# A change to a kernel

A Trainium2 kernel in raw Bass. Each change is traced through the code before it is run; then its result is given, and at the end why.

## The inputs

From the reference program:

~~~python
D_MODEL = 1024
BATCH = 1
SEQ = 512
DEPTH = 2
GRID_W = 64
CTX_LEN = 256
N_MIXERS = 2
EPS = 1e-6
NEG_INF = -1e30
GLA_HEADS = 4
GLA_DK = D_MODEL // 2
GLA_DV = D_MODEL
GLA_HK = GLA_DK // GLA_HEADS
GLA_HV = GLA_DV // GLA_HEADS
GLA_GATE_RANK = 16
GLA_GATE_NORM = 16.0
GLA_CHUNK = 64
GLA_IN = 2 * GLA_DK + 2 * GLA_DV + 2 * GLA_GATE_RANK
SWA_HEADS = 16
SWA_KV_HEADS = 2
SWA_HD = 64
SWA_WINDOW = 128
SWA_BLOCK = 128
SWA_Q = SWA_HEADS * SWA_HD
SWA_KV = SWA_KV_HEADS * SWA_HD
SWA_QKV = SWA_Q + 2 * SWA_KV
ROPE_THETA = 10000.0
FFN_HIDDEN = ((8 * D_MODEL + 3 * 256 - 1) // (3 * 256)) * 256
kernel_name = "hybrid_gla_swa_sink_prefix_dit"
f32 = jnp.float32
_drawn_inputs = setup_inputs
def setup_inputs(seed: int = 0) -> dict:
    key = jax.random.key(seed)
    ks = jax.random.split(key, 20)
    n_gla = (DEPTH + 1) // 2
    n_swa = DEPTH // 2
    D = D_MODEL
    def nrm(k, shape, s):
        return jax.random.normal(k, shape, f32) * s
    return {
        "x": nrm(ks[0], (BATCH, SEQ, D), 1.0),
        "c": nrm(ks[1], (BATCH, D), 1.0),
        "ctx": nrm(ks[2], (BATCH, CTX_LEN, D), 1.0),
        "c_ctx": nrm(ks[3], (D,), 1.0),
        "w_ada": nrm(ks[4], (DEPTH, D, 6 * D), 0.5 * D ** -0.5),
        "b_ada": nrm(ks[5], (DEPTH, 6 * D), 0.01),
        "norm_mix": 1.0 + nrm(ks[6], (DEPTH, D), 0.02),
        "norm_ffn": 1.0 + nrm(ks[7], (DEPTH, D), 0.02),
        "gla_w_in": nrm(ks[8], (n_gla, D, GLA_IN), D ** -0.5),
        "gla_w_gate_up": nrm(ks[9], (n_gla, 2, GLA_GATE_RANK, GLA_DK), GLA_GATE_RANK ** -0.5),
        "gla_b_gate_up": nrm(ks[10], (n_gla, 2, GLA_DK), 0.1),
        "gla_w_o": nrm(ks[11], (n_gla, GLA_DV, D), GLA_DV ** -0.5),
        "gla_o_norm": 1.0 + nrm(ks[12], (n_gla, GLA_HV), 0.02),
        "swa_w_qkv": nrm(ks[13], (n_swa, D, SWA_QKV), D ** -0.5),
        "swa_b_qkv": nrm(ks[14], (n_swa, SWA_QKV), 0.01),
        "swa_w_o": nrm(ks[15], (n_swa, SWA_Q, D), SWA_Q ** -0.5),
        "swa_sinks": nrm(ks[16], (n_swa, SWA_HEADS), 0.5),
        "ffn_w_in": nrm(ks[17], (DEPTH, D, 2 * FFN_HIDDEN), D ** -0.5),
        "ffn_w_out": nrm(ks[18], (DEPTH, FFN_HIDDEN, D), FFN_HIDDEN ** -0.5),
        "norm_final": 1.0 + nrm(ks[19], (D,), 0.02),
    }
def setup_inputs(seed=0):
    import zlib
    import numpy as np
    out = dict(_drawn_inputs(seed))
    spreads = {}
    factors = {'b_ada': 3.748,
     'norm_mix': 6.835,
     'norm_ffn': 6.624,
     'gla_b_gate_up': 6.378,
     'gla_o_norm': 8.0,
     'swa_b_qkv': 37.402,
     'swa_sinks': 8.0,
     'norm_final': 8.071}
    for name, (base, spread) in spreads.items():
        noise = np.random.default_rng([zlib.crc32(name.encode()), seed]).standard_normal(out[name].shape)
        drawn = base * np.exp(spread * noise) if base else spread * noise
        out[name] = __import__('jax').numpy.asarray(drawn.astype(out[name].dtype))
    for name, factor in factors.items():
        out[name] = (out[name] * factor).astype(out[name].dtype)
    return out
~~~

## The kernel

This version passes the check below. Parts that the changes do not touch are left out, as marked.

~~~python
import concourse.bass as bass
import numpy as np
from concourse import mybir
from concourse.alu_op_type import AluOpType as ALU
F32 = mybir.dt.float32
F32R = mybir.dt.float32r
BF16 = mybir.dt.bfloat16
I32 = mybir.dt.int32
U8 = mybir.dt.uint8
ACT = mybir.ActivationFunctionType
AX = mybir.AxisListType
P = 128
D = 1024
DC = D // P
LX, LC = 512, 256
T = LC + LX
TILES = T // P
CTX, LAT = (0, LC), (LC, T)
# ... lines 19 to 22 left out
GH, GK, GV = 4, 128, 256
# ... lines 24 to 27 left out
SH, HD, WB = 16, 64, 128
NB = LX // WB
NEG = -1e30
QK0, V0, R0, GO0, F0 = 0, 4, 8, 12, 16
FFN_SLABS = FC + 4 * len(PARTS)
KV0 = F0 + FFN_SLABS
# ... lines 34 to 36 left out
N_SLABS = F1 + FFN_SLABS
N_UNITS = 2 * 6 * D // 256 - 8
V_BADA, V_NMIX, V_NFFN, V_NFIN, V_BG, V_ON, V_BQ, V_C, V_CC = 0, 96, 112, 128, 136, 144, 146, 156, 164
NVEC = 172
def trunk(nc, x, c, ctx_in, c_ctx, w_ada, b_ada, norm_mix, norm_ffn, gla_w_in, gla_w_gate_up, gla_b_gate_up,
# ... lines 42 to 46 left out
    def at(name, offset, shape, dt=F32):
        size = int(np.prod(shape[1:])) * {F32: 4, F32R: 4, I32: 4, BF16: 2, U8: 1}[dt]
        assert base + offset + size <= nc.sbuf_usable_end, name
        return nc.alloc_sbuf_tensor_at(name, shape, dt, offset=base + offset)
    ROW = T * 4
    xT = at("xT", 0, [P, DC, T])
    H = DC * ROW
# ... lines 54 to 58 left out
    y_fin = at("y_fin", H, [P, DC, LX])
# ... lines 60 to 66 left out
    A = ADA + SLAB
# ... lines 68 to 73 left out
    q_st = at("q_st", A, [P, SH, LX], F32R)
    k_st = at("k_st", A + SH * LX * 4, [P, 2, 2, T], F32R)
    v_tok = at("v_tok", A + SH * LX * 4 + 4 * ROW, [P, TILES, P])
    y_out = at("y_out", A, [P, 4, D])
    TM = A + 2 * DC * ROW
    tmp = [at(f"tmp{j}", TM + j * ROW, [P, T]) for j in range(4)]
    sq = [at(f"sq{j}", TM + (4 + j) * ROW, [P, T]) for j in range(2)]
    ssq = at("ssq", TM + 6 * ROW, [P, T])
    dgl = at("dgl", TM + 7 * ROW, [P, TILES, P])
# ... lines 83 to 92 left out
    kend2 = at("kend2", TM + 6 * ROW, [P, 2, T])
    r_act = at("r_act", TM + 8 * ROW, [P, 2, T])
    S = at("S", TM + 10 * ROW, [P, 2, 2, GV])
    A_f = at("A_f", TM + 10 * ROW + 4096, [P, 3, P])
    A_b = at("A_b", TM + 10 * ROW + 5632, [P, 3, P])
    g_low = at("g_low", TM + 10 * ROW + 7168, [48, T])
    g_up = at("g_up", TM + 10 * ROW + 10240, [48, GH * GK])
    g_w = at("g_w", TM, [P, DC, P])
    g_wlo = at("g_wlo", TM, [P, DC, P], F32R)
# ... lines 102 to 107 stand in the diff
    sinT = at("sinT", TM + 35456, [P, LX])
    vT = at("vT", TM + 37504, [P, T])
    dgp = at("dgp", TM + 40576, [P, 2, P])
    ident_b = at("ident_b", TM + 41600, [P, P], BF16)
    m_prev = at("m_prev", TM + 41856, [P, P], BF16)
    m_next = at("m_next", TM + 42112, [P, P], BF16)
    off = [TM + 43008]
# ... lines 115 to 118 left out
    ident = small("ident", [P, P])
# ... lines 120 to 123 left out
    vec = small("vec", [P, NVEC])
    mods = small("mods", [P, 96, 2])
    cT = small("cT", [P, DC, 2])
    cT4 = small("cT4", [P, DC, 4], F32R)
    u_row = small("u_row", [4, 256])
    sel = small("sel", [4, 2])
    amul = small("amul", [P, DC, 2])
    std = small("std", [P, TILES])
    rstd = small("rstd", [P, TILES])
# ... lines 133 to 139 left out
    ps = nc.alloc_psum_tensor("ps", [P, 8 * 512], F32)
    def bank(b, lo=0, n=512):
        return ps[:, b * 512 + lo:b * 512 + lo + n]
    S67 = bank(6, 256, T)
    def sem(name):
        return nc.alloc_semaphore(name)
    in_vec, in_x, in_ada, in_gw, in_cos = sem("in_vec"), sem("in_x"), [sem(f"in_ada{j}") for j in range(8)], sem("in_gw"), sem("in_cos")
    in_w = [sem("in_w0"), sem("in_w1")]
    in_unit, out_done = sem("in_unit"), sem("out_done")
    whi_ok, wlo_ok, slab_done = sem("whi_ok"), sem("wlo_ok"), sem("slab_done")
    out_free = [sem("out_free0"), sem("out_free1")]
    ada_done, row_ok, turned, mod_ok = sem("ada_done"), sem("row_ok"), sem("turned"), sem("mod_ok")
    pre_done, pre_ok, uhi_ok, ulo_ok, c4h_ok, c4_ok, band_ok = (sem(s) for s in (
        "pre_done", "pre_ok", "uhi_ok", "ulo_ok", "c4h_ok", "c4_ok", "band_ok"))
    const_ok, resets_ok, vtp_done, vec_ok, c_ok, xt_done = sem("const_ok"), sem("resets_ok"), sem("vtp_done"), sem("vec_ok"), sem("c_ok"), sem("xt_done")
    x_ok, sq_ok, sum_ok, ssq_ok = sem("x_ok"), sem("sq_ok"), sem("sum_ok"), sem("ssq_ok")
    ss_done, std_ok, rs_ok, dg_ok, bc_done = sem("ss_done"), sem("std_ok"), sem("rs_ok"), sem("dg_ok"), sem("bc_done")
    amul_ok, t_ok, hh_ok, h_ok = sem("amul_ok"), sem("t_ok"), sem("hh_ok"), sem("h_ok")
    sg_ok, ah_ok, a_ok = sem("sg_ok"), sem("ah_ok"), sem("a_ok")
    gw_ok, gwh_ok, gwl_ok, gl_done, gl_ok = sem("gw_ok"), sem("gwh_ok"), sem("gwl_ok"), sem("gl_done"), sem("gl_ok")
    z_done, za_ok, ze_ok, zl_ok, zm_ok, ls_ok, cs_ok = (sem(s) for s in ("z_done", "za_ok", "ze_ok", "zl_ok", "zm_ok", "ls_ok", "cs_ok"))
    e1_ok, e2_ok, e3_ok, d3_ok, qd_ok, ke_ok, ki_ok = (sem(s) for s in ("e1_ok", "e2_ok", "e3_ok", "d3_ok", "qd_ok", "ke_ok", "ki_ok"))
    kt_done, kk_ok, a_done, am_ok, as_ok = (sem(s) for s in ("kt_done", "kk_ok", "a_done", "am_ok", "as_ok"))
    kv_done, s_ok, inter_done, core_done = (sem(s) for s in ("kv_done", "s_ok", "inter_done", "core_done"))
    osq_ok, f1_ok, f2_ok, goh_ok, go_ok = (sem(s) for s in ("osq_ok", "f1_ok", "f2_ok", "goh_ok", "go_ok"))
    y_ok, sw_ok, yc_ok, yr_ok, qh_ok, ql_ok, vb_ok, vt_done, vt_ok = (sem(s) for s in (
        "y_ok", "sw_ok", "yc_ok", "yr_ok", "qh_ok", "ql_ok", "vb_ok", "vt_done", "vt_ok"))
# ... lines 167 to 180 stand in the diff
        return ap.rearrange("p (m o) -> p m o", o=1).to_broadcast([ap.shape[0], ap.shape[1], n])
    def seg(b0, chunk, s):
        if chunk == 0:
            return ps[:, b0 * 512 + 256 + s[0]:b0 * 512 + 256 + s[1]]
        return bank(b0, 0, LC) if s == CTX else bank(b0 + 2)
# ... lines 186 to 192 left out
    def _(sp):
        def load_slab(n, i, pieces, kc=8):
            if n >= 2:
                sp.wait_ge(slab_done, n - 1 + 2 * i)
            for dst, src in pieces(n % 2):
                sp.dma_start(dst, src).then_inc(in_w[n % 2], 16)
# ... lines 199 to 211 left out
        def load_unit(a, i=0):
            if a == 0:
                sp.wait_ge(pre_done, 8)
            else:
                sp.wait_ge(ada_done, a + i)
# ... lines 217 to 219 left out
        with nc.allow_non_contiguous_dma(reason="small vectors"):
            sp.dma_start(vec_a[:, :], b_ada.rearrange("l (e p) -> (l e) p", p=P)).then_inc(in_vec, 16)
            r = 0
            for src in (norm_mix.rearrange("l (e p) -> (l e) p", p=P), norm_ffn.rearrange("l (e p) -> (l e) p", p=P),
# ... lines 224 to 228 left out
                sp.dma_start(vec_b[r:r + m, :], src).then_inc(in_vec, 16)
                r += m
            sp.dma_start(sinks[:, :], swa_sinks).then_inc(in_vec, 16)
        sp.dma_start(x_in[:, 0:2, :], ctx_in[0].rearrange("(a p) d -> p a d", p=P)).then_inc(in_x, 16)
        sp.dma_start(x_in[:, 2:TILES, :], x[0].rearrange("(a p) d -> p a d", p=P)).then_inc(in_x, 16)
# ... lines 234 to 236 left out
        for n in range(R0 + 4):
            load_slab(n, 0, cols(gla_w_in[0], n * 256))
            load_unit(n)
            if n == 2:
                sp.wait_ge(gw_ok, 1)
                with nc.allow_non_contiguous_dma(reason="16 gate columns"):
                    for g in range(2):
# ... lines 244 to 246 left out
                        sp.dma_start(g_up[32 * g:32 * g + RANK, :], gla_w_gate_up[0, g]).then_inc(in_gw, 16)
# ... lines 248 to 265 left out
        ffn(0, F0)
        sp.dma_start(cosT[:, :], rope_cos).then_inc(in_cos, 16)
        sp.dma_start(sinT[:, :], rope_sin).then_inc(in_cos, 16)
        load_slab(KV0, 0, cols(swa_w_qkv[0], 1024))
        for n in range(Q0, Q0 + 4):
            load_slab(n, 0, cols(swa_w_qkv[0], (n - Q0) * 256))
        for n in range(SO0, F1):
            load_slab(n, 0, cols(swa_w_o[0], (n - SO0) * 256))
# ... lines 274 to 279 stand in the diff
    def _(pool):
        ready = [0]
# ... lines 282 to 286 left out
        step(pool.memset(ident[:, :], 0.0))
        step(pool.affine_select(out=ident[:, :], in_=ident[:, :], compare_op=ALU.not_equal, fill=1.0, base=0,
# ... lines 289 to 301 left out
        pool.wait_ge(z_done, 2 * GH)
        pool.tensor_copy(ident_b[:, :], ident[:, :]).then_inc(band_ok, 1)
        done = 1
        for m, sgn in ((m_prev, 1), (m_next, -1)):
            pool.memset(m[:, :], 0.0).then_inc(band_ok, 1)
            pool.wait_ge(band_ok, done + 1)
# ... lines 308 to 313 stand in the diff
            return pe.matmul(o, w, r, start=start, stop=stop, skip_group_check=skip)
        def slab(n, i, rhs, segs, kc=8, before={}, k_wait=None, turns=None):
# ... lines 316 to 318 left out
            if n in FREE_BEFORE:
                m = FREE_BEFORE[n]
                pe.wait_ge(out_free[m % 2], m // 2 + 1)
            if n >= 2:
                pe.wait_ge(out_free[s], n // 2 + i)
# ... lines 324 to 343 left out
            return (lambda s: go[:, k // 2, 0, k % 2, s[0]:s[1]]), (lambda s: go[:, k // 2, 1, k % 2, s[0]:s[1]])
        def so_in(k):
# ... lines 346 to 357 stand in the diff
                                  k == DC - 1 and w is ada_lo)
# ... lines 359 to 367 stand in the diff
            for t in tiles:
                last = mm(bank(6, 8 + t, 1), lane[:, t * P:(t + 1) * P], ones[:, 0:1], True, True)
            last.then_inc(ss_done, 1)
        def spread(m, tiles, diag):
            pe.wait_ge(dg_ok, m + 1)
            if 0 in tiles:
                mm(bank(6, 256, 256), ones[:, :], diag(0, 2), True, True)
            mm(bank(7), ones[:, :], diag(2, TILES), True, True).then_inc(bc_done, 1)
# ... lines 376 to 378 left out
        pe.transpose(bank(7, 96, NVEC - 96), vec_b[:, :], ident[0:NVEC - 96, 0:NVEC - 96]).then_inc(vtp_done, 1)
        pe.wait_ge(in_x, 32)
        for ch in range(DC):
            if ch >= 2:
                pe.wait_ge(x_ok, ch - 1)
# ... lines 384 to 389 left out
        pe.wait_ge(x_ok, DC - 1)
        for j in range(9):
# ... lines 392 to 397 left out
            if j > 0:
                pe.wait_ge(pre_ok, j)
                for e in range(2):
                    last = mm(bank(0, 4 * j - 4 + 2 * e, 2), pre_row[0:2, 256 * (j - 1) + e * P:256 * (j - 1) + (e + 1) * P],
                              sel[0:2, :], True, True)
        last.then_inc(turned, 1)
        stats_no = [0]
        def norm(tiles):
            m = stats_no[0]
            stats_no[0] += 1
            statistics(m, tiles)
            spread(m, tiles, lambda a, b: dgl[:, a:b, :])
        def h_wait(l, per):
# ... lines 411 to 416 stand in the diff
        pe.wait_ge(gwl_ok, 1)
        pe.wait_ge(row_ok, V0)
        for k in range(DC):
            for j, (w, r) in enumerate(((g_whi, h_hi), (g_whi, h_lo), (g_wlo, h_hi))):
                for sg in BOTH:
                    last = mm(S67[:, sg[0]:sg[1]], w[:, k, :], r[:, k, sg[0]:sg[1]], k == 0 and j == 0,
                              k == DC - 1 and j == 2)
        last.then_inc(gl_done, 1)
        for n in range(V0, V0 + 4):
            s, b0 = n % 2, slab_banks(n)
            pe.wait_ge(wlo_ok, n + 1)
            pe.wait_ge(out_free[s], n // 2)
# ... lines 429 to 440 left out
        def gate_pre(h, d):
            if h > 0:
                pe.wait_ge(f2_ok, 2 * h) if d == 0 else pe.wait_ge(f1_ok, h)
            if d == 0:
                pe.wait_ge(mod_ok, R0 + 1 + h)
            elif h == 0:
                pe.wait_ge(out_free[1], V0 // 2 + 2)
            b = 6 if d == 0 else 3
            for sg in BOTH:
                o = ps[:, b * 512 + 256 + sg[0]:b * 512 + 256 + sg[1]]
                last = mm(o, g_up[32 * d:32 * d + RANK, h * GK:(h + 1) * GK], g_low[32 * d:32 * d + RANK, sg[0]:sg[1]],
                          True, True)
            last.then_inc(z_done, 1)
# ... lines 454 to 460 stand in the diff
                last = pe.transpose(ps[:, f:f + P], tmp[2 + d][:, t * P:(t + 1) * P], ident[:, :])
# ... lines 462 to 466 left out
        def core(h):
            pe.wait_ge(ki_ok, 2 * h + 2)
# ... lines 469 to 474 stand in the diff
                        last = mm(bank(3 + 2 * r + d, (t % 3) * P, P), ki(h, d, a, b), qd(h, d, a, b), True, True)
# ... lines 476 to 487 left out
            pe.wait_ge(out_free[h % 2], (R0 + h) // 2 + 1)
# ... lines 489 to 529 left out
        for n in range(GO0, F0):
            slab(n, 0, go_in, BOTH, k_wait=(lambda k: pe.wait_ge(go_ok, k + 1)) if n == GO0 else None,
# ... lines 532 to 564 left out
        pe.wait_ge(mod_ok, F0 + 1)
# ... lines 566 to 568 left out
        slab(KV0, 0, h_in, BOTH, k_wait=h_wait(2, 2))
# ... lines 570 to 616 left out
        def weighted(u):
            b, g, par = u // 4, (u // 2) % 2, u % 2
            lo, hi = keys(b)
            tiles = [0, 1] + list(range(lo // P, hi // P))
# ... lines 621 to 628 left out
        pe.wait_ge(ql_ok, 17)
# ... lines 630 to 642 left out
        for n in range(SO0, F1):
            if n == SO0:
                pe.wait_ge(ex_ok, NS)
                pe.wait_ge(pa_ok, NS)
                pe.wait_ge(so_ok, 8)
# ... lines 648 to 663 stand in the diff
            s = n % 2
            act.wait_ge(in_w[s], 32 * (n // 2 + 1) + 32 * i)
            act.activation(w_hi[s][:, 0:kc, :], w_raw[s][:, 0:kc, :], ACT.Copy).then_inc(whi_ok, 1)
        def unit_split(a, i=0):
            act.wait_ge(in_unit, 16 * (a + 1) + i * 16)
# ... lines 669 to 675 stand in the diff
            act.wait_ge(x_ok, m + 1)
            if m >= 2:
                act.wait_ge(sum_ok, m - 1)
            act.activation(sq[ch % 2][:, a:T], xT[:, ch, a:T], ACT.Square).then_inc(sq_ok, 1)
        def deviation(m, n_elems, t0=0):
            act.wait_ge(ss_done, m + 1)
            act.activation(std[:, t0:TILES], bank(6, 8 + t0, TILES - t0), ACT.Sqrt, bias=eps_t[:, 0:1],
                           scale=1.0 / n_elems).then_inc(std_ok, 1)
        def modulate(l, segs, sh):
            for ch in range(DC):
                for s in segs:
                    m = H_BASE[l] + ch * len(segs) + segs.index(s)
                    act.wait_ge(t_ok, m + 1)
                    act.activation(h_hi[:, ch, s[0]:s[1]], tmp[ch % 2][:, s[0]:s[1]], ACT.Identity,
                                   bias=mods[:, sh + ch, int(s == CTX):int(s == CTX) + 1]).then_inc(hh_ok, 1)
# ... lines 691 to 693 left out
        act.activation(cT[:, :, 1], vec[:, V_CC:V_CC + 8], ACT.Silu).then_inc(c_ok, 1)
        act.wait_ge(c_ok, 1)
        act.activation(cT4[:, :, 0:2], cT[:, :, :], ACT.Copy).then_inc(c4h_ok, 1)
        for ch in range(DC):
            squares("pre", ch, 0)
        for j in range(8):
            act.wait_ge(pre_done, j + 1)
            act.activation(pre_row[:, 256 * j:256 * (j + 1)], ps[0:2, (4 + j % 4) * 512:(4 + j % 4) * 512 + 256], ACT.Copy)\
               .then_inc(pre_ok, 1)
        split(0)
        deviation(0, D)
        BOTH = (CTX, LAT)
# ... lines 706 to 711 stand in the diff
                for s in BOTH:
                    f = 2 * n + ch
                    last = act.activation(gla_q[:, f % 4, f // 4, s[0]:s[1]], seg(b0, ch, s), ACT.Copy)
            last.then_inc(out_free[n % 2], 1)
            unit_row(n)
        act.wait_ge(in_gw, 64)
        act.activation(g_whi[:, :, :], g_w[:, :, :], ACT.Copy).then_inc(gwh_ok, 1)
        act.wait_ge(gl_done, 1)
# ... lines 720 to 725 stand in the diff
                m = 2 * h + d
                b = 6 if d == 0 else 3
# ... lines 728 to 731 left out
                act.activation(tmp[d][:, :], ps[:, b * 512 + 256:b * 512 + 1024], ACT.Abs,
                               bias=vec[:, V_BG + 4 * d + h:V_BG + 4 * d + h + 1]).then_inc(za_ok, 1)
            for d in range(2):
                act.wait_ge(za_ok, 2 * h + d + 1)
                act.activation(tmp[d][:, :], tmp[d][:, :], ACT.Exp, scale=-1.0).then_inc(ze_ok, 1)
            for d in range(2):
                act.wait_ge(ze_ok, 2 * h + d + 1)
                act.activation(tmp[d][:, :], tmp[d][:, :], ACT.Ln, bias=ones[:, 0:1]).then_inc(zl_ok, 1)
            for d in range(2):
                act.wait_ge(cs_ok, 2 * h + d + 1)
                e1, e2 = ((qd_f[:, :], ki_f[:, :]), (kend2[:, 0, :], kend2[:, 1, :]))[d]
# ... lines 743 to 748 stand in the diff
        def keys_in(h, d):
            m = 2 * h + d
# ... lines 751 to 753 left out
            act.activation(kend[:, d, :, :].rearrange("p t n -> p (t n)"), ps[:, b * 512 + 256:b * 512 + 1024], ACT.Copy).then_inc(kk_ok, 1)
        def head_tail(h):
            deviation(1 + h, GV)
            for v in range(2):
                act.wait_ge(f2_ok, 2 * h + v + 1)
                act.activation(go[:, h, 0, v, :], tmp[1 + 2 * v][:, :], ACT.Copy).then_inc(goh_ok, 1)
        for h in range(GH):
            n = R0 + h
# ... lines 762 to 765 left out
            act.wait_ge(slab_done, n + 1)
            for ch in range(2):
# ... lines 768 to 774 stand in the diff
            for v in range(2):
                last = act.activation(tmp[v][:, :], ps[:, 3 * 512 + v * T:3 * 512 + (v + 1) * T], ACT.Square)
            last.then_inc(osq_ok, 1)
# ... lines 778 to 783 stand in the diff
        deviation(5, D)
        def ffn(l, n0, segs):
            a = segs[0][0]
            n, u = n0, l * FC
            def up(n, i, u, fu, kc):
                split(n + 1, i, kc)
                if has_unit(n):
                    unit_split(n, i * 2)
# ... lines 792 to 796 left out
                act.wait_ge(out_free[s], n // 2 + 1 + i)
                act.activation(a_hi[:, bass.ds(fu, 1), a:T].rearrange("p o t -> p (o t)"), tmp[2 + s][:, a:T], ACT.Copy).then_inc(ah_ok, 1)
# ... lines 799 to 801 left out
            for part, (f0, fc) in enumerate(PARTS):
# ... lines 803 to 811 left out
                if part < 2:
                    with act.Fori(0, 2) as i:
                        for e in range(2):
                            split(n + e + 1, i)
                            if has_unit(n):
                                unit_split(n + e, i * 2)
                                unit_row(n + e, i * 2)
                else:
                    for e in range(4):
                        if n + e + 1 < N_SLABS:
                            split(n + e + 1, 0, fc if e < 3 else 8)
                        for ch in range(2):
                            squares(f"ffn{l}", 2 * e + ch, a)
                n += 4
# ... lines 826 to 843 stand in the diff
        last.then_inc(vb_ok, 1)
        act.wait_ge(yr_ok, 1)
        for g in range(2):
# ... lines 847 to 864 stand in the diff
            u, hh = i // 4, i % 4
            nb = keys_n(u // 4) // P
            act.wait_ge(tb_done, i + 1)
            bk = 4 + (2 * i + 1) % 3
            act.activation(pT[:, u % 2, 3:nb, hh * P:(hh + 1) * P],
                           bank(bk, 0, (nb - 3) * P).rearrange("p (a q) -> p a q", q=P), ACT.Copy).then_inc(pb_ok, 1)
        def out_hi(v):
            b, g = v // 2, v % 2
            act.wait_ge(pv_done, 2 * v + 2)
            act.activation(so_hi[:, 4 * g:4 * g + 4, b * WB:(b + 1) * WB],
                           bank(7).rearrange("p (a q) -> p a q", q=P), ACT.Copy).then_inc(soh_ok, 1)
        for i in range(64):
# ... lines 877 to 880 left out
            act.activation(pr[i % 3][:, 0:nk + 1], ps[:, (i % 2) * 1024:(i % 2) * 1024 + nk + 1], ACT.Exp,
                           bias=neg_max[:, i % 4:i % 4 + 1], scale=HD ** -0.5, accum_out=den[:, i % 4:i % 4 + 1])\
# ... lines 883 to 892 left out
        for n in range(SO0, F1):
            split(n + 1)
            for ch in range(2):
                squares("swa", 2 * (n - SO0) + ch, LC)
        deviation(7, D, 2)
# ... lines 898 to 905 stand in the diff
            s = n % 2
            dve.wait_ge(whi_ok, n + 1 + 2 * i)
            dve.tensor_tensor(w_lo[s][:, 0:kc, :], w_raw[s][:, 0:kc, :], w_hi[s][:, 0:kc, :].bitcast(F32),
                              ALU.subtract).then_inc(wlo_ok, 1)
        def sum_square(stage, ch, a, last):
            m = X_BASE[stage] + ch
# ... lines 912 to 914 left out
            else:
                dve.wait_ge(sum_ok, m)
                dve.tensor_tensor(ssq[:, a:T], ssq[:, a:T], sq[ch % 2][:, a:T], ALU.add).then_inc(sum_ok, 1)
# ... lines 918 to 920 left out
        def diagonal(m, dst, t0=0):
            dve.wait_ge(std_ok, m + 1)
            dve.reciprocal(rstd[:, t0:TILES], std[:, t0:TILES]).then_inc(rs_ok, 1)
            dve.wait_ge(rs_ok, m + 1)
            idb = ident[:, :].rearrange("p (o n) -> p o n", o=1).to_broadcast([P, TILES - t0, P])
            dve.tensor_tensor(dst, idb, v3(rstd[:, t0:TILES], P), ALU.mult).then_inc(dg_ok, 1)
        def normalise(l, m, segs, sc, nw, sh):
            dve.scalar_tensor_tensor(amul[:, :, :], mods[:, sc:sc + 8, :], 1.0, v3(vec[:, nw:nw + 8], 2),
                                     ALU.add, ALU.mult).then_inc(amul_ok, 1)
            diagonal(m, dgl[:, 0 if len(segs) == 2 else 2:TILES, :], 0 if len(segs) == 2 else 2)
            dve.wait_ge(amul_ok, l + 1)
            dve.wait_ge(bc_done, m + 1)
            items = [(ch, s) for ch in range(DC) for s in segs]
            def scaled(j):
# ... lines 935 to 938 left out
                dve.scalar_tensor_tensor(tmp[ch % 2][:, s[0]:s[1]], xT[:, ch, s[0]:s[1]], amul[:, ch, c_:c_ + 1],
                                         S67[:, s[0]:s[1]], ALU.mult, ALU.mult).then_inc(t_ok, 1)
            scaled(0)
            for j, (ch, s) in enumerate(items):
# ... lines 943 to 946 left out
                dve.scalar_tensor_tensor(h_lo[:, ch, s[0]:s[1]], tmp[ch % 2][:, s[0]:s[1]],
# ... lines 948 to 960 stand in the diff
            dve.wait_ge(slab_done, n + 1 + 2 * i)
            for ch in range(2):
                for sg in segs:
                    xs = xT[:, bass.ds(d0 + ch, 1), sg[0]:sg[1]].rearrange("p o t -> p (o t)")
                    last = dve.scalar_tensor_tensor(xs, seg(3 * s, ch, sg),
                                                    mods[:, bass.ds(gate + d0 + ch, 1), int(sg == CTX)],
                                                    xs, ALU.mult, ALU.add)
                if mark and ch == 0:
                    last.then_inc(x_ok, 1)
            if mark:
                last.then_inc(x_ok, 1)
                dve.wait_ge(x_ok, mark(n))
                dve.sem_inc(out_free[s], 1)
            else:
                last.then_inc(out_free[s], 1)
        dve.wait_ge(const_ok, N_CONST)
        dve.wait_ge(vtp_done, 1)
        dve.tensor_copy(vec[:, :], bank(7, 0, NVEC)).then_inc(vec_ok, 1)
# ... lines 979 to 982 left out
        dve.tensor_scalar(sinks[:, :], sinks[:, :], HD ** 0.5, None, ALU.mult).then_inc(sink_ok, 1)
        for ch in range(DC):
            dve.wait_ge(xt_done, ch + 1)
            f = (ch % 2) * 1024 + 256
            dve.tensor_copy(xT[:, ch, :], ps[:, f:f + T]).then_inc(x_ok, 1)
# ... lines 988 to 991 left out
        dve.tensor_tensor(cT4[:, :, 2:4], cT[:, :, :], cT4[:, :, 0:2].bitcast(F32), ALU.subtract).then_inc(c4_ok, 1)
        dve.wait_ge(turned, 1)
        dve.wait_ge(vec_ok, 1)
        dve.tensor_tensor(mods[:, 0:16, :], bank(0, 0, 32).rearrange("p (e m) -> p e m", m=2),
                          v3(vec[:, 0:16], 2), ALU.add).then_inc(mod_ok, 1)
        dve.wait_ge(mod_ok, 1)
        BOTH = (CTX, LAT)
        split(0)
        normalise(0, 0, BOTH, 8, V_NMIX, 0)
        dve.wait_ge(h_ok, 16)
# ... lines 1002 to 1016 stand in the diff
            for j in range(3):
# ... lines 1018 to 1023 stand in the diff
                b = 6 if d == 0 else 3
                dve.wait_ge(za_ok, 2 * h + d + 1)
                dve.tensor_scalar(tmp[2 + d][:, :], ps[:, b * 512 + 256:b * 512 + 1024],
                                  vec[:, V_BG + 4 * d + h:V_BG + 4 * d + h + 1], 0.0, ALU.add, ALU.min)\
                   .then_inc(zm_ok, 1)
            for d in range(2):
# ... lines 1030 to 1032 left out
                dve.tensor_tensor(tmp[2 + d][:, :], tmp[2 + d][:, :], tmp[d][:, :], ALU.subtract).then_inc(ls_ok, 1)
# ... lines 1034 to 1040 left out
                dve.tensor_tensor(tmp[2 + d][:, :].rearrange("p (n c) -> p n c", c=CHUNK),
                                  c3[:, :, e:e + 1].to_broadcast([P, NCH, CHUNK]), c3, ALU.subtract).then_inc(d3_ok, 1)
            for d in range(2):
                m = 2 * h + d
                q_to, k_to = ((qd_f[:, :], ki_f[:, :]), (q, k))[d]
                e1, e2 = ((qd_f[:, :], ki_f[:, :]), (kend2[:, 0, :], kend2[:, 1, :]))[d]
                dve.wait_ge(e3_ok, m + 1)
# ... lines 1048 to 1053 stand in the diff
                    dve.wait_ge(ki_ok, m)
                    dve.wait_ge(qd_ok, m + 1)
                dve.tensor_tensor(k_to, k, e2, ALU.mult).then_inc(ki_ok, 1)
        def mask_i(m):
            return m[:, :].bitcast(I32).rearrange("p (o n) -> p o n", o=1).to_broadcast([P, 3, P])
        def core(h):
            for r in range(2):
# ... lines 1061 to 1068 left out
                dve.tensor_tensor(tmp[3][:, 384 * r:384 * r + 384].rearrange("p (t n) -> p t n", n=P), A_f[:, :, :],
                                  A_b[:, :, :], ALU.add).then_inc(as_ok, 1)
            for s in range(11):
# ... lines 1072 to 1076 left out
                for d, order in enumerate((S_F, S_B)):
# ... lines 1078 to 1080 left out
                    else:
                        last = dve.scalar_tensor_tensor(S[:, d, s % 2, :], S[:, d, (s - 1) % 2, :],
                                                        dec[:, d, order[s]:order[s] + 1], kv, ALU.mult, ALU.add)
                last.then_inc(s_ok, 1)
        def head_sum(h):
            dve.wait_ge(osq_ok, h + 1)
            dve.tensor_tensor(tmp[0][:, :], tmp[0][:, :], tmp[1][:, :], ALU.add).then_inc(ssq_ok, 1)
            dve.wait_ge(ssq_ok, 2 + h)
            for v in range(2):
                last = dve.tensor_tensor(tmp[1 + 2 * v][:, :], ps[:, 3 * 512 + v * T:3 * 512 + (v + 1) * T],
# ... lines 1091 to 1097 stand in the diff
                dve.scalar_tensor_tensor(tmp[1 + 2 * v][:, :], tmp[1 + 2 * v][:, :], vec[:, V_ON + v:V_ON + v + 1],
                                         S67, ALU.mult, ALU.mult).then_inc(f2_ok, 1)
            for v in range(2):
                dve.wait_ge(goh_ok, 2 * h + v + 1)
                dve.tensor_tensor(go[:, h, 1, v, :], tmp[1 + 2 * v][:, :], go[:, h, 0, v, :].bitcast(F32),
                                  ALU.subtract).then_inc(go_ok, 1)
        for h in range(GH):
# ... lines 1105 to 1117 stand in the diff
            residual(n, 0, segs, gate, d0, lambda n: base_x + 2)
            for ch in range(2):
                sum_square(stage, d0 + ch, segs[0][0], d0 + ch == DC - 1)
            if unit:
# ... lines 1122 to 1127 stand in the diff
            n, u = n0, l * FC
            def up(n, i, u, fu, kc):
                split(n + 1, i, kc)
                if has_unit(n):
                    unit_split(n, i * 2)
# ... lines 1133 to 1137 left out
                last.then_inc(out_free[s], 1)
# ... lines 1139 to 1141 left out
                dve.tensor_tensor(lo, tmp[2 + s][:, a:T], hi.bitcast(F32), ALU.subtract).then_inc(a_ok, 1)
            normalise(2 * l + 1, m, segs, l * 48 + 32, V_NFFN + 8 * l, l * 48 + 24)
            for part, (f0, fc) in enumerate(PARTS):
# ... lines 1145 to 1155 left out
                if part < 2:
                    with dve.Fori(0, 2) as i:
                        for e in range(2):
# ... lines 1159 to 1162 left out
                            if has_unit(n):
                                store_unit(units_before(n) + e, i * 2)
                else:
                    for e in range(4):
                        if n + e + 1 < N_SLABS:
                            split(n + e + 1, 0, fc if e < 3 else 8)
                        plain(n + e, f"ffn{l}", 2 * e, l * 48 + 40, segs, False)
# ... lines 1170 to 1184 stand in the diff
        for g in range(2):
            for r in range(2):
# ... lines 1187 to 1208 stand in the diff
            nk = keys_n(i // 16)
            dve.wait_ge(sc_done, i + 1)
            dve.tensor_reduce(row_max[:, i % 4:i % 4 + 1], ps[:, (i % 2) * 1024:(i % 2) * 1024 + nk + 1], AX.X, ALU.max)\
               .then_inc(mx_ok, 1)
            dve.wait_ge(mx_ok, i + 1)
            dve.tensor_scalar(neg_max[:, i % 4:i % 4 + 1], row_max[:, i % 4:i % 4 + 1], -(HD ** -0.5), None, ALU.mult)\
# ... lines 1215 to 1223 left out
        def out_lo(v):
            b, g = v // 2, v % 2
            dve.wait_ge(soh_ok, v + 1)
            dst = (slice(None), slice(4 * g, 4 * g + 4), slice(b * WB, (b + 1) * WB))
            dve.tensor_tensor(so_lo[dst], bank(7).rearrange("p (a q) -> p a q", q=P), so_hi[dst].bitcast(F32),
                              ALU.subtract).then_inc(so_ok, 1)
        maxima(0)
        for i in range(64):
# ... lines 1232 to 1234 left out
            dve.reciprocal(rden[:, i % 4:i % 4 + 1], den[:, i % 4:i % 4 + 1]).then_inc(rd_ok, 1)
# ... lines 1236 to 1245 left out
        out_lo(7)
        for n in range(SO0, F1):
# ... lines 1248 to 1258 stand in the diff
    from concourse.bass_utils import run_bass_kernel_spmd
    nc = bacc.Bacc("TRN2", target_bir_lowering=False, num_devices=1)
# ... lines 1261 to 1281 left out
~~~

## The check

Each version is built for the chip and then run in the instruction-level simulator with its race detector on. The run must end, and the outputs must be finite and agree with the reference within bounds. A version can fail by a data race, a semaphore race, a deadlock, NaN or inf, wrong values, a read of memory that it has not written, or a refusal by the build. The simulator fills memory that was never written with NaN and refuses most reads of bytes that still belong to an earlier tile.

## Change 1, to the kernel above

~~~diff
--- before.py
+++ after.py
@@ -102,6 +102,9 @@
     g_whi = at("g_whi", TM + 4096, [P, DC, P], F32R)
     y_rot = at("y_rot", TM, [P, T])
     y_sw = at("y_sw", TM + ROW, [P, LX])
+    q_rot = [at("q_rot0", TM, [P, LX]), at("q_rot1", TM + 5120, [P, LX]),
+             at("q_rot2", TM + 9216, [P, LX])]
+    q_sw = [at("q_sw0", TM + ROW, [P, LX]), at("q_sw1", TM + 7168, [P, LX]), at("q_sw2", TM + 11264, [P, LX])]
     pr = [at(f"pr{j}", TM + ROW + 2048 + j * 2592, [P, 648]) for j in range(3)]
     pT = at("pT", TM + 12928, [P, 2, 5, 512])
     cosT = at("cosT", TM + 33408, [P, LX])
@@ -167,14 +170,22 @@
     sink_ok, sc_done, mx_ok, nm_ok, ex_ok, rd_ok, pn_ok = (sem(s) for s in ("sink_ok", "sc_done", "mx_ok", "nm_ok", "ex_ok", "rd_ok", "pn_ok"))
     ta_done, tb_done, pa_ok, pb_ok, pv_done, soh_ok, so_ok = (sem(s) for s in (
         "ta_done", "tb_done", "pa_ok", "pb_ok", "pv_done", "soh_ok", "so_ok"))
-    yf_ok, yt_done, yo_ok = sem("yf_ok"), sem("yt_done"), sem("yo_ok")
+    yf_ok, yt_done, yo_ok, yd_ok = sem("yf_ok"), sem("yt_done"), sem("yo_ok"), sem("yd_ok")
     X_BASE = {"pre": 0, "gla": 8, "ffn0": 16, "swa": 24, "ffn1": 32}
     H_BASE = {0: 0, 1: 16, 2: 32, 3: 48}
     def units_before(n):
         return min(n, N_UNITS)
+    def whole(a):
+        return R0 <= a < GO0
+    def unit_bank(a):
+        return 5 if whole(a) else 6
+    def splits_before(a):
+        return a if a < R0 else a - GH
     def has_unit(n):
         return n < N_UNITS
     FREE_BEFORE = {9: 8, 10: 9, 11: 10, 12: 11}
+    def y_bank(t, ch):
+        return ((3, 4), (5, 7), (0, 1), (2, 6))[t][ch // 4]
     def slab_banks(n):
         return 0 if R0 <= n < GO0 else 3 * (n % 2)
     def v3(ap, n):
@@ -274,6 +285,7 @@
         ffn(1, F1)
         for t in range(4):
             sp.wait_ge(yo_ok, t + 1)
+            sp.wait_ge(yd_ok, t + 1)
             sp.dma_start(out[0, t * P:(t + 1) * P, :], y_out[:, t, :]).then_inc(out_done, 16)
         sp.wait_ge(out_done, 64)
     @block.gpsimd
@@ -308,6 +320,10 @@
             pool.affine_select(out=m[:, :], in_=m[:, :], compare_op=ALU.is_ge, fill=NEG, base=0,
                                pattern=[[sgn, P]], channel_multiplier=-sgn).then_inc(band_ok, 1)
             done += 2
+        for ch in range(DC):
+            pool.wait_ge(x_ok, X_BASE["ffn1"] + ch + 1)
+            pool.tensor_scalar(y_fin[:, ch, :], xT[:, ch, LC:T], vec[:, V_NFIN + ch:V_NFIN + ch + 1], None, ALU.mult)\
+                .then_inc(yf_ok, 1)
     @block.tensor
     def _(pe):
         def mm(o, w, r, start, stop, skip=False):
@@ -346,12 +362,12 @@
             return (lambda s: so_hi[:, k, s[0] - LC:s[1] - LC]), (lambda s: so_lo[:, k, s[0] - LC:s[1] - LC])
         def unit(a, i=0):
             pe.wait_ge(mod_ok, a + 1 + i)
-            if a < F0:
+            if whole(a):
                 pe.wait_ge(in_unit, 16 * (a + 1) + i * 16)
                 for k in range(DC):
                     last = mm(ps[0:2, 6 * 512:6 * 512 + 256], cT[:, k, :], ada_w[:, k, :], k == 0, k == DC - 1)
             else:
-                pe.wait_ge(ulo_ok, a - F0 + 1 + i)
+                pe.wait_ge(ulo_ok, splits_before(a) + 1 + i)
                 for k in range(DC):
                     for w in (ada_hi, ada_lo):
                         last = mm(ps[0:4, 6 * 512:6 * 512 + 256], cT4[:, k, :], w[:, k, :], k == 0 and w is ada_hi,
@@ -359,9 +375,9 @@
             last.then_inc(ada_done, 1)
         def unit_turn(a, i=0):
             pe.wait_ge(row_ok, a + 1 + i)
-            m = 2 if a < F0 else 4
+            m = 2 if whole(a) else 4
             for e in range(2):
-                last = mm(bank(6, 2 * e, 2), u_row[0:m, e * P:(e + 1) * P], sel[0:m, :], True, True)
+                last = mm(bank(unit_bank(a), 2 * e, 2), u_row[0:m, e * P:(e + 1) * P], sel[0:m, :], True, True)
             last.then_inc(turned, 1)
         def statistics(m, tiles, lane=ssq):
             pe.wait_ge(ssq_ok, m + 1)
@@ -411,6 +427,7 @@
             return lambda k: pe.wait_ge(h_ok, H_BASE[l] + per * (k + 1))
         norm(range(TILES))
         BOTH = (CTX, LAT)
+        pe.wait_ge(c4_ok, 1)
         for n in range(QK0, QK0 + 4):
             slab(n, 0, h_in, BOTH, k_wait=h_wait(0, 2) if n == 0 else None, turns=n - 1 if n > 0 else None)
             unit(n)
@@ -454,7 +471,7 @@
         def k_turn(h, d):
             pe.wait_ge(ke_ok, 2 * h + d + 1)
             if d == 0:
-                pe.wait_ge(mod_ok, R0 + 2 + h)
+                pe.wait_ge(row_ok, R0 + 1 + h)
             b = 6 if d == 0 else 3
             for t in range(TILES):
                 f = b * 512 + 256 + t * P
@@ -469,6 +486,8 @@
             pe.wait_ge(qd_ok, 2 * h + 2)
             pe.wait_ge(kk_ok, 2 * h + 2)
             for r in range(2):
+                if r == 1:
+                    pe.wait_ge(mod_ok, R0 + 2 + h)
                 for d in range(2):
                     for t in range(3 * r, 3 * r + 3):
                         a, b = t * P, (t + 1) * P
@@ -648,16 +667,22 @@
             slab(n, 0, so_in, (LAT,))
         norm(range(2, TILES))
         ffn(1, F1, (LAT,), 1)
-        norm(range(2, TILES))
-        for t in range(4):
-            if t == 0:
-                pe.wait_ge(yf_ok, 8)
-            if t >= 2:
-                pe.wait_ge(yo_ok, t - 1)
-            for ch in range(DC):
-                last = pe.transpose(ps[:, (t % 2) * 1024 + ch * P:(t % 2) * 1024 + (ch + 1) * P],
-                                    y_fin[:, ch, t * P:(t + 1) * P], ident[:, :])
-            last.then_inc(yt_done, 1)
+        def result(tiles, chunks):
+            for ch in chunks:
+                pe.wait_ge(yf_ok, ch + 1)
+                for t in tiles:
+                    last = pe.transpose(bank(y_bank(t, ch), ch % 4 * P, P), y_fin[:, ch, t * P:(t + 1) * P],
+                                        ident[:, :])
+            return last
+        pe.wait_ge(out_free[1], N_SLABS // 2)
+        result((0, 1), range(6))
+        pe.wait_ge(out_free[0], (N_SLABS + 1) // 2)
+        result((2,), range(6))
+        result((3,), range(4))
+        statistics(stats_no[0], range(2, TILES))
+        result((0, 1, 2), (6, 7)).then_inc(yt_done, 1)
+        pe.wait_ge(std_ok, stats_no[0] + 1)
+        result((3,), range(4, DC)).then_inc(yt_done, 1)
     @block.scalar
     def _(act):
         def split(n, i=0, kc=8):
@@ -669,7 +694,7 @@
             act.activation(ada_hi[:, :, :], ada_w[:, :, :], ACT.Copy).then_inc(uhi_ok, 1)
         def unit_row(a, i=0):
             act.wait_ge(ada_done, a + 1 + i)
-            m = 2 if a < F0 else 4
+            m = 2 if whole(a) else 4
             act.activation(u_row[0:m, :], ps[0:m, 6 * 512:6 * 512 + 256], ACT.Copy).then_inc(row_ok, 1)
         def squares(stage, ch, a):
             m = X_BASE[stage] + ch
@@ -706,6 +731,7 @@
         modulate(0, BOTH, 0)
         for n in range(QK0, QK0 + 4):
             split(n + 1)
+            unit_split(n)
             act.wait_ge(slab_done, n + 1)
             b0 = slab_banks(n)
             for ch in range(2):
@@ -720,6 +746,7 @@
         act.activation(g_low[:, :], ps[0:48, 6 * 512 + 256:8 * 512], ACT.Copy).then_inc(gl_ok, 1)
         for n in range(V0, V0 + 4):
             split(n + 1)
+            unit_split(n)
             unit_row(n)
         def decays(h):
             for d in range(2):
@@ -743,6 +770,8 @@
                 act.activation(e1, tmp[d][:, :], ACT.Exp, scale=1 / GATE_NORM).then_inc(e1_ok, 1)
                 act.wait_ge(d3_ok, 2 * h + d + 1)
                 act.activation(tmp[2 + d][:, :], tmp[2 + d][:, :], ACT.Exp, scale=1 / GATE_NORM).then_inc(e3_ok, 1)
+                if d == 1:
+                    unit_row(R0 + h)
                 act.activation(e2, tmp[d][:, :], ACT.Exp, scale=-1 / GATE_NORM).then_inc(e2_ok, 1)
                 ends = tmp[d][:, :].rearrange("p (n c) -> p n c", c=CHUNK)[:, :, (CHUNK - 1) * (1 - d)]
                 act.activation(dec[:, d, :], ends, ACT.Exp, scale=1 / GATE_NORM)
@@ -768,7 +797,6 @@
                 for s in BOTH:
                     last = act.activation(r_act[:, ch, s[0]:s[1]], seg(0, ch, s), ACT.Silu)
             last.then_inc(out_free[n % 2], 1)
-            unit_row(n)
             keys_in(h, 0)
             keys_in(h, 1)
             act.wait_ge(inter_done, 11 * (h + 1))
@@ -778,6 +806,7 @@
         head_tail(3)
         for n in range(GO0, F0):
             split(n + 1)
+            unit_split(n)
             for ch in range(2):
                 squares("gla", 2 * (n - GO0) + ch, 0)
             unit_row(n)
@@ -826,18 +855,18 @@
         ffn(0, F0, BOTH)
         deviation(6, D)
         modulate(2, BOTH, 48)
-        def rotate_in(n, ch, s, dst, bias, m):
+        def rotate_in(n, ch, s, dst, sw, bias):
             src = seg(3 * (n % 2), ch, s)
             act.activation(dst, src, ACT.Identity, bias=vec[:, bias:bias + 1])
             lat = seg(3 * (n % 2), ch, LAT)
             for q in range(4):
                 o, r = 32 * q, 32 * (q ^ 1)
-                last = act.activation(y_sw[o:o + 32, :], lat[r:r + 32, :], ACT.Identity,
+                last = act.activation(sw[o:o + 32, :], lat[r:r + 32, :], ACT.Identity,
                                       bias=vec[r:r + 32, bias:bias + 1])
             return last
         split(Q0)
         act.wait_ge(slab_done, KV0 + 1)
-        rotate_in(KV0, 0, (0, T), y_rot[:, :], V_BQ + 8, 0).then_inc(y_ok, 1)
+        rotate_in(KV0, 0, (0, T), y_rot[:, :], y_sw[:, :], V_BQ + 8).then_inc(y_ok, 1)
         for s in BOTH:
             last = act.activation(vT[:, s[0]:s[1]], seg(3 * (KV0 % 2), 1, s), ACT.Identity,
                                   bias=vec[:, V_BQ + 9:V_BQ + 10])
@@ -847,18 +876,21 @@
             for r in range(2):
                 last = act.activation(k_st[64 * r:64 * r + 64, 0, g, :], y_rot[64 * g:64 * g + 64, :], ACT.Copy)
         last.then_inc(qh_ok, 1)
+        def high(f):
+            act.wait_ge(yr_ok, 2 + f)
+            for r in range(2):
+                act.activation(q_st[64 * r:64 * r + 64, 2 * f + r, :], q_rot[f % 3][64 * r:64 * r + 64, :], ACT.Copy)\
+                   .then_inc(qh_ok, 1)
         for n in range(Q0, Q0 + 4):
             split(n + 1)
             act.wait_ge(slab_done, n + 1)
             for ch in range(2):
                 f = 2 * (n - Q0) + ch
-                act.wait_ge(ql_ok, 1 + 2 * f)
-                last = rotate_in(n, ch, LAT, y_rot[:, 0:LX], V_BQ + f, f)
-                last.then_inc(y_ok, 1)
-                act.wait_ge(yr_ok, 2 + f)
-                for r in range(2):
-                    act.activation(q_st[64 * r:64 * r + 64, 2 * f + r, :], y_rot[64 * r:64 * r + 64, 0:LX], ACT.Copy)\
-                       .then_inc(qh_ok, 1)
+                act.wait_ge(ql_ok, max(2 * f - 3, 1))
+                rotate_in(n, ch, LAT, q_rot[f % 3][:, :], q_sw[f % 3], V_BQ + f).then_inc(y_ok, 1)
+                if f > 0:
+                    high(f - 1)
+        high(7)
         def keys_n(b):
             return 256 + (min(b + 2, NB) - max(b - 1, 0)) * WB
         def part_b(i):
@@ -898,8 +930,9 @@
         ffn(1, F1, (LAT,))
         deviation(8, D, 2)
         for t in range(4):
-            act.wait_ge(yt_done, t + 1)
-            act.activation(y_out[:, t, :], ps[:, (t % 2) * 1024:(t % 2 + 1) * 1024], ACT.Copy).then_inc(yo_ok, 1)
+            act.wait_ge(rs_ok, 9)
+            act.wait_ge(yt_done, 1 + t // 3)
+            act.activation(y_out[:, t, 0:512], bank(y_bank(t, 0)), ACT.Copy, scale=rstd[:, 2 + t:3 + t]).then_inc(yo_ok, 1)
     @block.vector
     def _(dve):
         def split(n, i=0, kc=8):
@@ -948,13 +981,13 @@
                                          mods[:, sh + ch, c_:c_ + 1], h_hi[:, ch, s[0]:s[1]].bitcast(F32),
                                          ALU.add, ALU.subtract).then_inc(h_ok, 1)
         def unit_split(a, i=0):
-            dve.wait_ge(uhi_ok, a - F0 + 1 + i)
+            dve.wait_ge(uhi_ok, splits_before(a) + 1 + i)
             dve.tensor_tensor(ada_lo[:, :, :], ada_w[:, :, :], ada_hi[:, :, :].bitcast(F32), ALU.subtract)\
                .then_inc(ulo_ok, 1)
         def store_unit(a, i=0):
             dve.wait_ge(turned, a + 2 + i)
             e = 16 + 2 * a + i * 2
-            dve.tensor_tensor(mods[:, bass.ds(e, 2), :], bank(6, 0, 4).rearrange("p (e m) -> p e m", m=2),
+            dve.tensor_tensor(mods[:, bass.ds(e, 2), :], bank(unit_bank(a), 0, 4).rearrange("p (e m) -> p e m", m=2),
                               v3(vec[:, bass.ds(V_BADA + e, 2)], 2), ALU.add).then_inc(mod_ok, 1)
         def residual(n, i, segs, gate, d0, mark):
             s = n % 2
@@ -1002,15 +1035,15 @@
         dve.memset(g_w[:, :, :], 0.0).then_inc(gw_ok, 1)
         for n in range(QK0, QK0 + 4):
             split(n + 1)
+            unit_split(n)
             if n == QK0 + 3:
                 dve.wait_ge(gwh_ok, 1)
                 dve.tensor_tensor(g_wlo[:, :, :], g_w[:, :, :], g_whi[:, :, :].bitcast(F32), ALU.subtract)\
                    .then_inc(gwl_ok, 1)
             store_unit(n)
-        dve.memset(A_f[:, :, :], 0.0)
-        dve.memset(A_b[:, :, :], 0.0)
         for n in range(V0, V0 + 4):
             split(n + 1)
+            unit_split(n)
             dve.wait_ge(slab_done, n + 1)
             h = n - V0
             b0 = slab_banks(n)
@@ -1018,6 +1051,8 @@
                 last = dve.tensor_copy(gla_v[:, h, 6 + 2 * j:8 + 2 * j, :].rearrange("p t n -> p (t n)"), bank(b0 + j))
             last.then_inc(out_free[n % 2], 1)
             store_unit(n)
+        dve.memset(A_f[:, :, :], 0.0)
+        dve.memset(A_b[:, :, :], 0.0)
         def decays(h):
             q, k = gla_q[:, h, 0, :], gla_q[:, h, 1, :]
             for d in range(2):
@@ -1048,6 +1083,8 @@
                 dve.tensor_tensor(tmp[2 + d][:, :], k, tmp[2 + d][:, :], ALU.mult).then_inc(ke_ok, 1)
                 dve.wait_ge(e1_ok, m + 1)
                 dve.scalar_tensor_tensor(q_to, q, GK ** -0.5, e1, ALU.mult, ALU.mult).then_inc(qd_ok, 1)
+                if d == 1:
+                    store_unit(R0 + h)
                 dve.wait_ge(e2_ok, m + 1)
                 if d == 1:
                     dve.wait_ge(ke_ok, m + 1)
@@ -1091,7 +1128,6 @@
                                          r_act[:, v, :], ALU.mult)
             last.then_inc(f1_ok, 1)
         def head_tail(h):
-            diagonal(1 + h, tmp[2][:, :].rearrange("p (t n) -> p t n", n=P))
             dve.wait_ge(bc_done, 2 + h)
             dve.wait_ge(f1_ok, h + 1)
             for v in range(2):
@@ -1105,13 +1141,14 @@
             n = R0 + h
             if h > 0:
                 head_sum(h - 1)
+                diagonal(h, tmp[2][:, :].rearrange("p (t n) -> p t n", n=P))
             split(n + 1)
             if h > 0:
                 head_tail(h - 1)
             decays(h)
-            store_unit(n)
             core(h)
         head_sum(3)
+        diagonal(4, tmp[2][:, :].rearrange("p (t n) -> p t n", n=P))
         head_tail(3)
         def plain(n, stage, d0, gate, segs, unit):
             base_x = X_BASE[stage] + d0
@@ -1122,6 +1159,7 @@
                 store_unit(units_before(n))
         for n in range(GO0, F0):
             split(n + 1)
+            unit_split(n)
             plain(n, "gla", 2 * (n - GO0), 16, BOTH, True)
         def ffn(l, m, n0, segs):
             a = segs[0][0]
@@ -1170,15 +1208,15 @@
                 n += 4
         ffn(0, 5, F0, BOTH)
         normalise(2, 6, BOTH, 48 + 8, V_NMIX + 8, 48)
-        def turn_halves(f, y):
+        def turn_halves(f, y, sw):
             dve.wait_ge(y_ok, f + 1)
             dve.tensor_tensor(y, y, cosT[:, :], ALU.mult)
-            dve.tensor_tensor(y_sw[:, :], y_sw[:, :], sinT[:, :], ALU.mult).then_inc(yc_ok, 1)
+            dve.tensor_tensor(sw[:, :], sw[:, :], sinT[:, :], ALU.mult).then_inc(yc_ok, 1)
             dve.wait_ge(yc_ok, f + 1)
-            dve.tensor_tensor(y, y, y_sw[:, :], ALU.add).then_inc(yr_ok, 1)
+            dve.tensor_tensor(y, y, sw[:, :], ALU.add).then_inc(yr_ok, 1)
         split(Q0)
         dve.wait_ge(in_cos, 32)
-        turn_halves(0, y_rot[:, LC:T])
+        turn_halves(0, y_rot[:, LC:T], y_sw)
         dve.wait_ge(vb_ok, 1)
         dve.sem_inc(out_free[KV0 % 2], 1)
         dve.wait_ge(qh_ok, 1)
@@ -1187,22 +1225,26 @@
                 last = dve.tensor_tensor(k_st[64 * r:64 * r + 64, 1, g, :], y_rot[64 * g:64 * g + 64, :],
                                          k_st[64 * g:64 * g + 64, 0, g, :].bitcast(F32), ALU.subtract)
         last.then_inc(ql_ok, 1)
+        def low(f):
+            for r in range(2):
+                dve.wait_ge(qh_ok, 2 + 2 * f + r)
+                dve.tensor_tensor(q_st[64 * (1 - r):64 * (1 - r) + 64, 2 * f + r, :],
+                                  q_rot[f % 3][64 * r:64 * r + 64, :],
+                                  q_st[64 * r:64 * r + 64, 2 * f + r, :].bitcast(F32), ALU.subtract)\
+                   .then_inc(ql_ok, 1)
         for n in range(Q0, Q0 + 4):
             split(n + 1)
             for ch in range(2):
                 f = 2 * (n - Q0) + ch
-                turn_halves(1 + f, y_rot[:, 0:LX])
+                turn_halves(1 + f, q_rot[f % 3][:, :], q_sw[f % 3])
                 if ch == 1:
                     dve.sem_inc(out_free[n % 2], 1)
-                for r in range(2):
-                    dve.wait_ge(qh_ok, 2 + 2 * f + r)
-                    dve.tensor_tensor(q_st[64 * (1 - r):64 * (1 - r) + 64, 2 * f + r, :],
-                                      y_rot[64 * r:64 * r + 64, 0:LX],
-                                      q_st[64 * r:64 * r + 64, 2 * f + r, :].bitcast(F32), ALU.subtract)\
-                       .then_inc(ql_ok, 1)
+                if f > 0:
+                    low(f - 1)
                 if n == Q0 and ch == 1:
                     dve.wait_ge(vt_done, 1)
                     dve.tensor_copy(v_tok[:, :, :].rearrange("p t n -> p (t n)"), S67).then_inc(vt_ok, 1)
+        low(7)
         def keys_n(b):
             return 256 + (min(b + 2, NB) - max(b - 1, 0)) * WB
         def maxima(i):
@@ -1248,11 +1290,13 @@
             split(n + 1)
             plain(n, "swa", 2 * (n - SO0), 48 + 16, (LAT,), False)
         ffn(1, 7, F1, (LAT,))
-        diagonal(8, dgl[:, 2:TILES, :], 2)
-        dve.wait_ge(bc_done, 9)
-        for ch in range(DC):
-            dve.scalar_tensor_tensor(y_fin[:, ch, :], xT[:, ch, LC:T], vec[:, V_NFIN + ch:V_NFIN + ch + 1], bank(7),
-                                     ALU.mult, ALU.mult).then_inc(yf_ok, 1)
+        dve.wait_ge(std_ok, 9)
+        dve.reciprocal(rstd[:, 2:TILES], std[:, 2:TILES]).then_inc(rs_ok, 1)
+        dve.wait_ge(rs_ok, 9)
+        for t in range(4):
+            dve.wait_ge(yt_done, 1 + t // 3)
+            dve.tensor_scalar(y_out[:, t, 512:1024], bank(y_bank(t, 4)), rstd[:, 2 + t:3 + t], None, ALU.mult)\
+               .then_inc(yd_ok, 1)
     block_cm.__exit__(None, None, None)
 def kernel(**inputs):
     import concourse.bacc as bacc
~~~

### Trace

1. Hunks in order.
 - New names `q_rot[0..2]` and `q_sw[0..2]` in TM.
 - New semaphore `yd_ok`, plus `whole`, `unit_bank`, `splits_before` and `y_bank`.
 - SP waits also on `yd_ok`; Pool now writes `y_fin`.
 - PE `unit` uses the hi/lo split except for units 8..11. `unit_turn` moves to bank 5 for those.
 - PE gets a `c4_ok` wait, `k_turn` waits on `row_ok`, and `core` waits on `mod_ok` at r=1.
 - The final norm and transposes become `result`.
 - Act and DVE gain `unit_split` in the QK, V and GO loops. `unit_row` and `store_unit` move into `decays`.
 - Q rotation is skewed by one (`high`, `low`).
 - The `A_f`/`A_b` memsets and `diagonal` move.
 - The output is scaled by `rstd` on Act and DVE.

2. Q buffers, with ROW = 3072. `q_rot0` is TM+0..2048, `q_sw0` 3072..5120, `q_rot1` 5120..7168, `q_sw1` 7168..9216, `q_rot2` 9216..11264, `q_sw2` 11264..13312. They are mutually disjoint. `q_sw2` crosses `pT` (12928), and `q_rot1` onward crosses `pr`. Can attention write those early? PE has `pe.wait_ge(ql_ok, 17)`, and the total is 1 + 8·2 = 17, so every `low` is over before the scores. `q_rot0`/`q_sw0` lie on `y_rot`/`y_sw`; f=0 waits `ql_ok` 1, which follows the last K read. Closed.

3. Rotation reuse.
 - f=0,1,2 wait `ql_ok` 1 and use fresh slots.
 - f=3 reuses slot 0 and waits max(3,1)=3, which is `low(0)` complete. `high(0)` preceded it, and the `q_sw0` read precedes `yr_ok` 2.
 - f=4 waits 5 for slot 1. f=7 waits 11, which is `low(4)` complete, for slot 1.
 - Counts: `high(f)` raises `qh_ok` to 2+2f+r+0, the value that `low(f)` waits for. `turn_halves(1+f)` waits `y_ok` f+2, as K gave the first.
 - Cycle? Act at f needs `low(f-2)`, which DVE runs in iteration f-1 after Act's `high(f-2)`, also in iteration f-1. No cycle.
 - `out_free` rises after `y_ok` of chunk 1, when both PSUM reads are over.

4. Unit counts. Units 0..7 give `ulo_ok` 1..8 and 12..15 give 9..12. Unit 16 waits 16-4+1 = 13. Act and DVE each make the same calls, so `uhi_ok` agrees. `cT4` has both halves because of `pe.wait_ge(c4_ok, 1)`.
 Is `ada_hi` overwritten while in use? Act waits `in_unit` 16(a+1), and SP loads unit a only at `ada_done` a, so unit a-1's matmuls have ended. Closed.

5. Deadlock in QK, trip n=1. Act `split(2)` needs slab 2, which SP issues after `load_unit(1)`. That needs `ada_done` 1, hence `ulo_ok` 1, supplied in trip 0. Trip 3: DVE's `gwh_ok` wait comes after `unit_split(3)`, and Act reaches `g_whi` after `unit_row(3)`, so PE's unit 3 is not starved. V and GO have the same shape. Closed.

6. What memory do the earlier `ada_hi`/`ada_lo` writes hit? Their addresses are in left-out lines. The moved `A_f`/`A_b` memsets come after `store_unit(7)`, whose `turned` wait puts them behind unit 7's matmuls, so an overlap there would be ordered. `g_low` (TM+37888..40960) is live through the V loop; an overlap with it would overwrite live data, and no printed line decides it. A pair of 8192-byte tiles from TM+21504 ends exactly at 37888, so a harmless placement exists. In GO, `unit_split(12)` on Act follows `head_tail(3)`, which waits `f2_ok` 8, so `r_act` reads are over. This stays open only on unseen lines.

7. R heads, bank 6. `k_turn(h,0)` writes bank 6 at 256 onward and now waits only `row_ok` R0+1+h. Who else reads bank 6 then? Act's row copy is covered by `row_ok`. DVE's `zm` read precedes `ke_ok`, also waited. `store_unit` reads bank 5 now. Closed.

8. Bank 5. `unit_turn(8+h)` waits `row_ok`, which Act raises inside `decays`, after both `z_done`. `gate_pre(h,1)` waited `f1_ok` h, so the previous head's reads of banks 3..5 are over; at h=0 it waited `out_free[1]`. The next writer is `core` at r=1, d=0: 3+2·1 = 5, and it waits `mod_ok` R0+2+h, meaning `store_unit` finished. The Trainium skill's PSUM page makes concurrent engine accesses to one bank and quadrant an error; this wait excludes it.
 Cycle? DVE stalls in `store_unit` only after giving `ke_ok` 2h+2 and `qd_ok`; Act reaches `unit_row` needing only `d3_ok` and the PE unit. The old `k_turn(h,0)` wait on `mod_ok` shows that `unit_turn` precedes it on PE. No cycle.

9. `diagonal` before `split(n+1)`: it waits `std_ok` for the previous head. PE's slab n already has its `w_lo` from the prior trip, so statistics need nothing from this split. `tmp[2]` was last read by `k_turn`, long complete before `osq_ok`. `rs_ok` order is unchanged.

10. Pool `y_fin`. `x_ok` 32+ch+1 follows the residual of chunk ch, in the last part's down slabs. `y_fin` covers 16384 bytes of the H region. Could PE still be reading `h_hi`? DVE waited `slab_done` of a down slab, and the tensor-engine page states that matmuls complete in program order, so the up slabs are finished. `vec` was ordered through DVE's `vec_ok` wait. All operands are SBUF, legal for Pool.

11. Output banks. FFN_SLABS = 22+12 = 34 and F1 = 59, so N_SLABS = 93. Slab 91 is odd (banks 3..5), slab 92 even (0..2). `out_free[1]` 46 frees banks 3..5 and `out_free[0]` 47 frees 0..2; both equal the number of slabs of that parity. Chunks 0..5 need only slabs up to 91. Bank 7's last readers, `normalise`, are over.
 Statistics write bank 6 columns 10..13. Tile 3's chunks 4..7 overwrite bank 6 only after `std_ok` 9, after Act's read. m is 8 at the end, so 9 fits `deviation(8, ...)`.

12. Readers. `yt_done` 1 covers tiles 0..2 entirely and 2 covers tile 3. Act reads banks 3,5,0,2; DVE reads 4,7,1,6. No sharing, and PE's remaining writes go only to bank 6 while tiles 0..2 are read. Both wait `rs_ok` 9. The halves 0:512 and 512:1024 of `y_out` are both awaited by SP. A `[P,1]` scale on an ACTIVATE is a form the Trainium skill's ScalarE page allows; tokens are on partitions there, matching `rstd[:, 2+t]`. The value x·w·rstd is unchanged.

13. Weighing: every printed ordering closes. The riskiest new access visible is the bank 5 use in the R heads, closed by `pe.wait_ge(mod_ok, R0 + 2 + h)`. The residual doubt is the placement of `ada_hi`/`ada_lo` against `g_low`. The forecast is a pass.

Verdict before the run: it passes the check (chance of passing: 77 in 100).

### Result

The version passed the check.

## Why change 1 passed

A near version failed with a data race:

~~~text
PsumBankConflict: PSUM bank conflict (core 0): PE WRITE(ps) and the earlier DVE READ(ps) both use PSUM bank 5, partitions 0-31, and nothing orders them: the earlier instruction is DVE instruction #1143 and engine PE is only synchronized with DVE instructions through #1141.
[cut]
~~~

From that version to this one:

~~~diff
--- before.py
+++ after.py
@@ -675,4 +675,5 @@
                                         ident[:, :])
             return last
+        pe.wait_ge(out_free[1], N_SLABS // 2)
         result((0, 1), range(6))
         pe.wait_ge(out_free[0], (N_SLABS + 1) // 2)
~~~

The easiest place to break is the new final transpose. `y_bank` gives tile 0 banks 3 and 4, and tile 1 banks 5 and 7. The last four down slabs are 89 to 92 (counts partly on left-out lines). Slab 91 is odd, so its latent products stand in bank 4 (chunk 4) and bank 5 (chunk 5), where DVE's `residual` reads them.

`result((0, 1), range(6))` starts with chunk 0, whose only own wait is `yf_ok` 1. Pool raises that after `x_ok` 33, which is slab 89's residual. It says nothing about slab 91. PE's earlier `out_free[1]` wait for slab 91 is 45, which covers the reads up to slab 89 only.

The passing version adds `pe.wait_ge(out_free[1], N_SLABS // 2)`, or 46. The last residual on that parity raises it after waiting for its own `x_ok`, so both reads of slab 91 are complete. Without the line, the run reports PE's write and DVE's earlier read in bank 5 unordered. The pair is likely chunk 0 of tile 1 against slab 91's chunk 5, as the message names the engines, the bank, the partitions and DVE #1143, but no tile or chunk. The rule, one bank and quadrant for one engine at a time, comes from the message and the Trainium skill's PSUM page.

On a chip. No chip run of this version is shown, and a pass in the simulator leaves that open.

The trace in hindsight. The forecast was right. Step 11 decided it: 46 odd slabs free banks 3 to 5, and 47 even slabs free banks 0 to 2. It did not say that `yf_ok` 1 alone leaves slab 91's read open, and step 13 ranked the R-head use of bank 5 as riskier.

Step 3 is false in "Act at f needs `low(f-2)`": `max(2 * f - 3, 1)` needs `low(f-3)`, since at f=3 it waits 3 = 1 + 2, which is `low(0)`. The absence of a cycle still holds.

Step 6 rested on unseen addresses of `ada_hi` and `ada_lo`. The simulator pass settles the doubt about `g_low` there for values and races. Step 11's slab total also rested on left-out constants.

To carry over. When new PE writes reuse the banks of the last slabs and start on early chunks, check that a wait covers the last DVE read of each bank, not just the chunk being transposed.
